# Two-layer recurrent mixer trunk with dense and routed expert feed-forward

A Trainium2 kernel in raw Bass, and a series of changes to it. Each change is traced through the code, then its result is given.

The kernel runs two mixer layers, a dense feed-forward block and a mixture of eight experts over 512 tokens, then a final norm. Weights arrive by DMA, the scalar engine makes a high part and the vector engine the remainder, and the tensor engine sums three products per block into PSUM banks. For the experts the pool engine scatters token rows into `h_sorted` by slot, and a run-time loop of trips loads two tiles, runs one expert's EU = 12 weight units and stores the result into `y_sorted`. At the end the pool engine gathers each token's two expert rows into the halves of `picked`, the vector engine weights and adds them, and the sync engine stores the normalised tiles. Every cross-engine order is a hand-counted semaphore; inside a trip the counts are written as multiples of the trip index `i`.

## The inputs

The reference program's inputs, by name, type and shape:

~~~text
x: float32 [1, 512, 1024]
c: float32 [1, 1024]
mix_norm: float32 [2, 1024]
mix_mod_w: float32 [2, 1024, 3072]
mix_mod_b: float32 [2, 3072]
w_in: float32 [2, 1024, 2560]
lru_conv_w: float32 [2, 4, 512]
lru_conv_b: float32 [2, 512]
lru_wa: float32 [2, 8, 64, 64]
lru_ba: float32 [2, 8, 64]
lru_wi: float32 [2, 8, 64, 64]
lru_bi: float32 [2, 8, 64]
lru_lambda: float32 [2, 512]
sc_conv_w: float32 [2, 3, 512]
gn_lru: float32 [2, 512]
gn_sc: float32 [2, 512]
w_out: float32 [2, 1024, 1024]
ffn_norm: float32 [2, 1024]
ffn_mod_w: float32 [2, 1024, 3072]
ffn_mod_b: float32 [2, 3072]
dense_w1: float32 [1, 1024, 2816]
dense_w3: float32 [1, 1024, 2816]
dense_w2: float32 [1, 2816, 1024]
router_w: float32 [1, 1024, 8]
router_b: float32 [1, 8]
exp_w1: float32 [1, 8, 1024, 1408]
exp_w3: float32 [1, 8, 1024, 1408]
exp_w2: float32 [1, 8, 1408, 1024]
final_norm: float32 [1024]
~~~

## The kernel

This version passes the check below. Parts that the changes do not touch are left out, as marked.

~~~python
from contextlib import ExitStack
import concourse.bass as bass
from concourse import mybir
F32 = mybir.dt.float32
F32R = mybir.dt.float32r
I32 = mybir.dt.int32
U32 = mybir.dt.uint32
ALU = mybir.AluOpType
ACT = mybir.ActivationFunctionType
AX = mybir.AxisListType
P = 128
EPS = 1e-6
LRU_C = 8.0
def trunk_kernel(nc, x, c, mix_norm, mix_mod_w, mix_mod_b, w_in, lru_conv_w, lru_conv_b, lru_wa, lru_ba,
                 lru_wi, lru_bi, lru_lambda, sc_conv_w, gn_lru, gn_sc, w_out, ffn_norm, ffn_mod_w,
                 ffn_mod_b, dense_w1, dense_w3, dense_w2, router_w, router_b, exp_w1, exp_w3, exp_w2,
                 final_norm, out):
    _, T, D = x.shape
    DEPTH = w_in.shape[0]
    K = D // P
    TT = T // P
    DL = lru_conv_w.shape[2]
    J = DL // P
    LT, ST = lru_conv_w.shape[1], sc_conv_w.shape[1]
    HD = lru_wa.shape[2]
    FF = dense_w1.shape[2]
    FB = FF // P
    assert T == 512 and K == 8 and J == 4 and HD * 2 == P and DEPTH == 2 and FB == 22
    E = router_w.shape[2]
    FE = exp_w1.shape[3]
    FEB = FE // P
    EG = 4
    EC = FE // EG
    assert E == 8 and FE % P == 0 and FE % EG == 0 and EC <= 512 and D == 1024
    MAX_TILES = 2 * T // P + E - 1
    MIN_TILES = 2 * T // P
    MAX_TRIPS = 2 * T // (2 * P) + E - 1
    TR = MAX_TRIPS + 1
    W2_CUT = [0, 3, 6, 9, FEB]
    WHOLE = [0] + [(g + 1) * EC // P for g in range(EG)]
    EU = 2 * EG + len(W2_CUT) - 1
    EUF = max(K * EC, 3 * D)
    RAWS = 4
    assert EU % RAWS == 0 and EU % 2 == 0 and max(b - a for a, b in zip(WHOLE, WHOLE[1:])) * P <= 512
    UF = 2048
    WIN_U = w_in.shape[2] // (2 * P)
    WOUT_U = D // (2 * P)
    UP_U = FB
    DOWN_U = 2 * K
    U_WIN, U_WOUT = [0, 0], [0, 0]
    U_WOUT[0] = WIN_U
    U_UP = U_WOUT[0] + WOUT_U
    U_DOWN = U_UP + UP_U
    U_WIN[1] = U_DOWN + DOWN_U
    U_WOUT[1] = U_WIN[1] + WIN_U
    U_END = U_WOUT[1] + WOUT_U
    MC = 3 * P
    MG = 3 * D // MC
    KH = K // 2
    with ExitStack() as ctx:
        def sem(name):
            return ctx.enter_context(nc.semaphore(name))
        top = [-(-nc.sbuf_base // 32) * 32]
        def at(name, shape, dt, offset):
            return nc.alloc_sbuf_tensor_at(name, shape, dt, offset=offset)
        def place(name, shape, dt=F32):
            size = 4
            for n in shape[1:]:
                size *= n
            t = at(name, shape, dt, top[0])
            top[0] += -(-size // 32) * 32
            assert top[0] <= nc.sbuf_usable_end, (name, top[0])
            return t
# ... lines 74 to 78 left out
        R_CW, R_CB, R_BA, R_BI, R_LAM, R_SW, R_GL, R_GS, R_C, R_FN, R_END = (
# ... lines 80 to 115 left out
        XPW = LT - 1 + T
# ... lines 117 to 124 left out
        CXW = ST - 1 + T
        cxpad = place("cxpad", [P, 2, CXW])
        csc = at("csc", [P, J, T], F32, area + 2 * 4 * K * T + 4 * 2 * J * P)
        hf = at("hf", [P, K, T], F32, area + 2 * 4 * K * T + 4 * 2 * J * P)
        rstd = at("rstd", [P, T], F32, area + 2 * 4 * K * T + 4 * 2 * J * P + 4 * K * T)
        xrow = at("xrow", [P, TT, D], F32, area)
        rows = at("rows", [P, 2, P], F32, area + 4 * TT * D)
        ZT = 2 * KH * MC // D
        ZEROS = -(-(MAX_TILES + 1) // ZT) + -(-(MAX_TILES + 1 - MIN_TILES) // ZT)
        top[0] = dense_at
        x_tok = place("x_tok", [P, TT, D])
        ht_hi = place("ht_hi", [P, K, 2 * P], F32R)
        ht_lo = place("ht_lo", [P, K, 2 * P], F32R)
        e_raw = place("e_raw", [P, RAWS, EUF])
        e_hi = place("e_hi", [P, 2, EUF], F32R)
# ... lines 140 to 163 left out
        h_sorted = nc.dram_tensor("h_sorted", ((MAX_TILES + 1) * P, D), F32)
        y_sorted = nc.dram_tensor("y_sorted", ((MAX_TILES + 1) * P, D), F32)
        banks = ctx.enter_context(nc.psum_tensor("banks", [P, 8, 512], F32))
        MODS_BANK = 7
        TOK_BANKS = (1, 2, 3, 7)
# ... lines 169 to 215 left out
        yh_done = sem("yh_done")
        yl_done = sem("yl_done")
        silu_done = sem("silu_done")
        prod_done = sem("prod_done")
        ah_done = sem("ah_done")
        al_done = sem("al_done")
        out_stored = [sem("out_stored0"), sem("out_stored1")]
        rw_loaded = sem("rw_loaded")
        iota_ready = sem("iota_ready")
        zeros_ready = sem("zeros_ready")
        zeros_stored = sem("zeros_stored")
        logits_done = sem("logits_done")
        tok_turned = sem("tok_turned")
# ... lines 229 to 245 left out
        hid_done = sem("hid_done")
        at_turned = sem("at_turned")
        at_hi_done = sem("at_hi_done")
        at_lo_done = sem("at_lo_done")
        y_read = sem("y_read")
        y_stored = sem("y_stored")
        trips_over = sem("trips_over")
        diag_ready = sem("diag_ready")
        row_done = sem("row_done")
        row_ready = sem("row_ready")
        picked_in = [sem("picked_in0"), sem("picked_in1")]
        mix_done = sem("mix_done")
        xo_ready = sem("xo_ready")
# ... lines 259 to 273 left out
        FH = FB // 2
        DOWN_F = FH * P
        def k_of(t, s, n=K):
            return t[:, s, 0:n * (UF // K if n == K else P)].rearrange("p (k n) -> p k n", k=n)
        def block_of(t, n):
            return t[:, bass.ds(n, 1), :].rearrange("p a t -> p (a t)")
        block = ctx.enter_context(nc.Block())
        @block.sync
        def _(sp):
            sp.dma_start(rows[0:24, 0, :], mod_b[0].rearrange("(r q) -> r q", q=P)).then_inc(rows_loaded, 16)
            for m in range(1, 4):
                sp.dma_start(rows[24 * m:24 * m + 24, 0, :],
# ... lines 286 to 290 left out
            for at_row, src in ((R_CW, lru_conv_w.rearrange("l t (r q) -> (l t r) q", q=P)),
# ... lines 292 to 299 left out
                                (R_FN, final_norm.rearrange("(r q) -> r q", q=P))):
                sp.dma_start(rows[at_row:at_row + src.shape[0], 1, :], src).then_inc(rows_loaded, 16)
            sp.dma_start(xrow[:], x[0].rearrange("(a p) d -> p a d", p=P)).then_inc(x_loaded, 16)
            def free(u):
                if not isinstance(u, int) or u >= 2:
                    sp.wait_ge(lo_done, u - 1)
            def load_cols(view, col, s, u):
                free(u)
                sp.dma_start(k_of(raw, s), view[:, :, bass.ds(col, 2 * P)]).then_inc(raw_loaded[s], 16)
            def mixer_loads(l):
                for s in range(2):
# ... lines 311 to 318 left out
            with sp.Fori(0, UP_U // 2) as g:
                for s in range(2):
                    free(g * 2 + (U_UP + s))
                    pair = raw[:, s, :].rearrange("p (w k n) -> p w k n", w=2, k=K)
                    for w, view in enumerate((w1_v, w3_v)):
                        sp.dma_start(pair[:, w], view[:, :, bass.ds(g * 2 * P + P * s, P)]).then_inc(raw_loaded[s], 16)
            with sp.Fori(0, K) as m:
                for s in range(2):
# ... lines 327 to 329 left out
            mixer_loads(1)
            sp.wait_ge(table_ready, 1)
            sp.wait_ge(zeros_stored, 16 * ZEROS)
            trips = sp.value_load(table[0:1, 3, 0:1], min_val=1, max_val=MAX_TRIPS)
            with sp.Fori(0, trips) as i:
                e = sp.value_load(table[0:1, 0, bass.ds(i, 1)], min_val=0, max_val=E - 1)
                for j in range(EU):
                    sp.wait_ge(e_lo_done, i * EU + (j + 1))
                    if j < 2 * EG:
                        view = e1_v if j % 2 == 0 else e3_v
                        src = view[bass.ds(e, 1), :, :, EC * (j // 2):EC * (j // 2 + 1)].rearrange("e p k n -> p (e k) n")
                        dst = e_raw[:, j % RAWS, 0:K * EC].rearrange("p (k n) -> p k n", k=K)
                    else:
                        f0, f1 = W2_CUT[j - 2 * EG], W2_CUT[j - 2 * EG + 1]
                        src = e2_v[bass.ds(e, 1), :, f0:f1, :].rearrange("e p f n -> p (e f) n")
                        dst = e_raw[:, j % RAWS, 0:(f1 - f0) * D].rearrange("p (f n) -> p f n", n=D)
                    sp.dma_start(dst, src).then_inc(e_loaded[j % RAWS], 16)
            for a in range(TT):
                sp.wait_ge(o_ready, a + 1)
                sp.dma_start(out[0, a * P:(a + 1) * P, :], mix[:, a % 2]).then_inc(out_stored[a % 2], 16)
            for n in range(2):
                sp.wait_ge(out_stored[n], 16 * TT // 2)
        @block.gpsimd
        def _(pool):
            made = [0]
            def make(ins):
                made[0] += 1
                ins.then_inc(const_ready, 1)
                pool.wait_ge(const_ready, made[0])
# ... lines 359 to 375 left out
            def mod_loads(m):
                view = mod_w[m].rearrange("(h k p) n -> p h k n", p=P, h=2)
                def load(g, h, n):
                    if n is not None:
                        pool.wait_ge(mod_step, n)
                    pool.dma_start(mod_buf[:, h], view[:, h, :, bass.ds(g * MC, MC)]).then_inc(mod_loaded[h], 16)
                if m == 0:
                    for h in range(2):
# ... lines 384 to 400 left out
            def pads(l):
                pool.wait_ge(hl_done, K * (2 * l + 1))
                nc.gpsimd.memset(xpad[:, :, 0:LT - 1], 0.0).then_inc(pad_ready, 1)
                pool.wait_ge(pad_ready, 2 * l + 1)
                nc.gpsimd.memset(cxpad[:, :, 0:ST - 1], 0.0).then_inc(pad_ready, 1)
                pool.wait_ge(pad_ready, 2 * l + 2)
# ... lines 407 to 412 left out
            pads(1)
            mod_loads(3)
            pool.wait_ge(mod_step, 8 * MG * 4)
            nc.gpsimd.memset(mod_buf[:], 0.0).then_inc(zeros_ready, 1)
            pool.wait_ge(zeros_ready, 1)
            zeros = mod_buf[:].rearrange("p h k n -> p (h k n)")
            for view, t0 in ((hs_v, 0), (ys_v, MIN_TILES)):
                for t in range(t0, MAX_TILES + 1, ZT):
                    n = min(ZT, MAX_TILES + 1 - t)
                    pool.dma_start(view[:, t:t + n, :], zeros[:, 0:n * D].rearrange("p (t d) -> p t d", t=n)
                                   ).then_inc(zeros_stored, 16)
            pool.wait_ge(zeros_stored, 16 * ZEROS)
            pool.wait_ge(slots_ready, 1)
            pool.wait_ge(tok_read, 2 * TT)
            for a in range(TT):
                for which in range(2):
                    pool.indirect_dma_start(
                        out=h_sorted.ap(), out_offset=bass.IndirectOffsetOnAxis(ap=slots_i[:, which, a:a + 1], axis=0),
                        in_=h_tok[:, a, :], in_offset=None).then_inc(sorted_stored, 16)
            pool.wait_ge(sorted_stored, 16 * 2 * TT)
            pool.wait_ge(table_ready, 1)
            def load_rows(i):
                t0 = pool.value_load(table[0:1, 1, bass.ds(i, 1)], min_val=0, max_val=MAX_TILES - 1)
                pool.dma_start(h_rows[:], hs_v[:, bass.ds(t0, 2), :]).then_inc(rows_in, 16)
            load_rows(0)
            trips = pool.value_load(table[0:1, 3, 0:1], min_val=1, max_val=MAX_TRIPS)
            with pool.Fori(0, trips) as i:
                pool.wait_ge(ht_turned, i * 4 + 4)
                load_rows(i + 1)
                pool.wait_ge(y_read, i + 2)
                t0 = pool.value_load(table[0:1, 1, bass.ds(i, 1)], min_val=0, max_val=MAX_TILES - 1)
                two = pool.value_load(table[0:1, 2, bass.ds(i, 1)], min_val=0, max_val=1)
                with pool.If(two > 0):
                    pool.dma_start(ys_v[:, bass.ds(t0, 2), :], y_rows[:]).then_inc(y_stored, 16)
                with pool.Else():
                    pool.dma_start(ys_v[:, bass.ds(t0, 1), :], y_rows[:, 0:1]).then_inc(y_stored, 16)
                pool.nop()
            pool.wait_ge(rows_in, trips * 16 + 16)
            pool.wait_ge(y_stored, trips * 16)
            pool.sem_inc(trips_over, 1)
            pool.wait_ge(trips_over, 1)
            for a in range(TT):
                if a >= 2:
                    pool.wait_ge(xo_ready, a - 1)
                for which in range(2):
                    pool.indirect_dma_start(
                        out=picked[:, a % 2, which, :], out_offset=None, in_=y_sorted.ap(),
                        in_offset=bass.IndirectOffsetOnAxis(ap=slots_i[:, which, a:a + 1], axis=0)
                    ).then_inc(picked_in[a % 2], 16)
        def stat_of(l, n):
            return 10 * l + n
        BASE = {}
# ... lines 465 to 470 left out
        PHASES = [("win0", U_WIN[0], WIN_U), ("wout0", U_WOUT[0], WOUT_U), ("up", U_UP, UP_U),
                  ("down", U_DOWN, DOWN_U), ("win1", U_WIN[1], WIN_U), ("wout1", U_WOUT[1], WOUT_U)]
        def unit_info(u):
            for name, first, n in PHASES:
                if first <= u < first + n:
                    per = 32 if name == "up" else 16
                    return BASE[name] + per * ((u - first) // 2 + 1), DOWN_F if name == "down" else UF
            return None
        @block.scalar
        def _(act):
            links = [0]
            def link(ins):
                links[0] += 1
                ins.then_inc(act_link, 1)
                act.wait_ge(act_link, links[0])
            def split(u, s, loaded=None, n=None):
                if loaded is None:
                    if u >= U_END:
                        return
                    loaded, n = unit_info(u)
                act.wait_ge(raw_loaded[s], loaded)
                if not isinstance(u, int) or u >= 2:
                    act.wait_ge(gemm_done, (u - 1) * 2)
                nc.scalar.activation(w_hi[:, s, 0:n], raw[:, s, 0:n], ACT.Copy).then_inc(hi_done, 1)
            act.sem_inc(proj_read, 4)
            act.wait_ge(par_ready, 2)
            nc.scalar.activation(silu_c[:], par2[:, R_C:R_C + K], ACT.Silu).then_inc(silu_ready, 1)
            link(nc.scalar.activation(small[:, 0], par2[:, R_LAM:R_LAM + 2 * J], ACT.Abs))
            nc.scalar.activation(small[:, 1], small[:, 0], ACT.Exp, scale=-1.0).then_inc(decay_step, 1)
            def square(n):
                act.wait_ge(x_upd, n + 1)
                if n >= 1:
                    act.wait_ge(ssq_acc, n)
                nc.scalar.activation(tmp_b[:], xT[:, n % K], ACT.Square).then_inc(sq_done, 1)
# ... lines 505 to 514 left out
                def modulate(k):
                    act.wait_ge(xr_ready, K * nth + k + 1)
                    nc.scalar.activation(hf[:, k], hf[:, k], ACT.Identity, bias=mods[:, nth, k:k + 1],
                                         scale=mod_gain[:, nth, k:k + 1]).then_inc(hf_done, 1)
# ... lines 519 to 524 left out
            def mixer(l):
# ... lines 526 to 560 left out
                def roots(pair):
                    for b in range(2):
                        act.wait_ge(v_ready, J * l + 2 * pair + b + 1)
                        nc.scalar.activation(tt[:, b], tt[:, b], ACT.Sqrt).then_inc(s_ready, 1)
                def group_squares(y, half, j):
                    n = 8 * l + 4 * half + j
                    act.wait_ge(y_ready, n + 1 if half else 8 * l + J)
                    if j >= 2:
                        act.wait_ge(stat_done, stat_of(l, 1 + 4 * half + j - 2) + 1)
                    elif half:
                        act.wait_ge(stat_done, stat_of(l, 1 + 2 + j) + 1)
                    nc.scalar.activation(tt[:, j % 2], y[:, j], ACT.Square).then_inc(ysq_done, 1)
                def group_root(half, j):
                    st = stat_of(l, 1 + 4 * half + j)
                    act.wait_ge(stat_done, st + 1)
                    if j >= 2:
                        act.wait_ge(yn_done, 8 * l + 4 * half + j - 1)
                    elif half:
                        act.wait_ge(yn_done, 8 * l + 2 + j + 1)
                    nc.scalar.activation(ta[:, j % 2], banks[:, 6 - st % 2], ACT.Sqrt, bias=eps[:]).then_inc(stat_read, 1)
                def group_hi(y, half, j):
                    n = 8 * l + 4 * half + j
                    act.wait_ge(yn_done, n + 1)
                    nc.scalar.activation(y_hi[:, 4 * half + j], y[:, j], ACT.Copy).then_inc(yh_done, 1)
# ... lines 585 to 610 left out
                    for i in range(2):
                        square(n0 + 2 * u + i)
                    split(U_WOUT[l] + u + 2, u % 2)
            def hidden(g, s, ahead):
                n = g * 2 + s
                act.wait_ge(gemm_done, (n + U_UP) * 2 + 1)
                act.wait_ge(prod_done, n)
                nc.scalar.activation(tmp_a[:], banks[:, 2 * s], ACT.Silu).then_inc(silu_done, 1)
                act.wait_ge(prod_done, n + 1)
                nc.scalar.activation(block_of(act_hi, n), tmp_b[:],
                                     ACT.Copy).then_inc(ah_done, 1)
                if ahead is None:
                    split(n + (U_UP + 2), s, BASE["up"] + 32 * (g + 2), UF)
                else:
                    split(ahead, s)
# ... lines 626 to 658 left out
            for which, t in enumerate((h_tok, x_tok)):
                for n in range(2 * TT):
                    m = 2 * TT * which + n
                    act.wait_ge(tok_turned, m + 1)
                    nc.scalar.activation(t[:, n // 2, 512 * (n % 2):512 * (n % 2) + 512], banks[:, TOK_BANKS[n % 4]],
                                         ACT.Copy).then_inc(tok_read, 1)
            def ht_split(i):
                for n in range(4):
                    bank = (4, 5, 0, 1)[n]
                    act.wait_ge(ht_turned, i * 4 + (n + 1))
                    nc.scalar.activation(ht_hi[:, 4 * (n % 2):4 * (n % 2) + 4, P * (n // 2):P * (n // 2) + P],
                                         banks[:, bank].rearrange("p (k n) -> p k n", k=4), ACT.Copy).then_inc(ht_hi_done, 1)
            def y_copy(n):
                for b in range(4):
                    ins = nc.scalar.activation(y_rows[:, b // 2, 512 * (b % 2):512 * (b % 2) + 512],
                                               banks[:, (6, 7, 2, 3)[b]], ACT.Copy)
                ins.then_inc(y_read, 1)
            def e_split(i, j):
                n = K * EC if j < 2 * EG else (W2_CUT[j - 2 * EG + 1] - W2_CUT[j - 2 * EG]) * D
                act.wait_ge(e_loaded[j % RAWS], i * (16 * EU // RAWS) + 16 * (j // RAWS + 1))
                act.wait_ge(e_used, i * EU + (j + 1))
                nc.scalar.activation(e_hi[:, j % 2, 0:n], e_raw[:, j % RAWS, 0:n], ACT.Copy).then_inc(e_hi_done, 1)
            def trip(i, tiles):
                def at_split(g):
                    f0, f1 = WHOLE[g], WHOLE[g + 1]
                    act.wait_ge(at_turned, i * EG + (g + 1))
                    for a in range(tiles):
                        ins = nc.scalar.activation(at_hi[:, f0:f1, P * a:P * a + P],
                                                   banks[:, 4 + a, 0:P * (f1 - f0)].rearrange("p (f n) -> p f n", n=P),
                                                   ACT.Copy)
                    ins.then_inc(at_hi_done, 1)
                e_split(i, 0)
                e_split(i, 1)
                act.wait_ge(e_used, i * EU + 2)
                y_copy(i)
                for j in range(EU - 2):
                    g = j // 2
                    if j < 2 * EG and j % 2 == 0:
                        act.wait_ge(e_used, i * EU + (j + 3))
                        act.wait_ge(hid_done, i * EG + g)
                        nc.scalar.activation(e_silu[:, 0:tiles], banks[:, 0:tiles, 0:EC], ACT.Silu).then_inc(e_silu_done, 1)
                    e_split(i, j + 2)
                    if j in (3, 5, 7):
                        at_split((j - 3) // 2)
                    if j == 8:
                        at_split(3)
                act.wait_ge(y_stored, i * 16)
                ht_split(i + 1)
            ht_split(0)
            trips = act.value_load(table[0:1, 3, 0:1], min_val=1, max_val=MAX_TRIPS)
            with act.Fori(0, trips) as i:
                two = act.value_load(table[0:1, 2, bass.ds(i, 1)], min_val=0, max_val=1)
                with act.If(two > 0):
                    trip(i, 2)
                with act.Else():
                    trip(i, 1)
                act.nop()
            act.wait_ge(e_used, trips * EU + 2)
            y_copy(trips)
            for which, t in enumerate((gate_row, gain_row)):
# ... lines 719 to 721 left out
            for a in range(TT):
                act.wait_ge(xo_ready, a + 1)
                nc.scalar.activation(mix[:, a % 2], x_tok[:, a], ACT.Square, accum_out=sums[:, 0, a:a + 1]).then_inc(osum_ready, 1)
                act.wait_ge(osum_ready, a + 1)
                nc.scalar.activation(sums[:, 1, a:a + 1], sums[:, 0, a:a + 1], ACT.Sqrt, bias=eps[:],
                                     scale=1.0 / D).then_inc(oroot_ready, 1)
        @block.vector
        def _(dve):
            links = [0]
            def link(ins):
                links[0] += 1
                ins.then_inc(vec_link, 1)
                dve.wait_ge(vec_link, links[0])
            def split(u, s, n=None):
                if n is None:
                    if u >= U_END:
                        return
                    n = unit_info(u)[1]
                dve.wait_ge(hi_done, u + 1)
                nc.vector.tensor_tensor(w_lo[:, s, 0:n], raw[:, s, 0:n], w_hi[:, s, 0:n].bitcast(F32),
                                        ALU.subtract).then_inc(lo_done, 1)
            def mod_group(n):
                dve.wait_ge(mod_mm, n)
                for h in range(2):
                    dve.wait_ge(mod_loaded[h], n * 16 + 16)
                    for k in range(KH):
                        i = KH * h + k
                        scalar = silu_c[:, i:i + 1]
                        if i == 0:
                            ins = nc.vector.tensor_scalar(mod_acc[:], mod_buf[:, h, k], scalar, None, ALU.mult)
                        else:
                            dve.wait_ge(mod_step, n * 8 + i)
                            ins = nc.vector.scalar_tensor_tensor(out=mod_acc[:], in0=mod_buf[:, h, k], scalar=scalar,
                                                                 in1=mod_acc[:], op0=ALU.mult, op1=ALU.add)
                        ins.then_inc(mod_step, 1)
            def mod_finish(m):
                dve.wait_ge(mod_mm, MG * (m + 1))
                link(nc.vector.tensor_tensor(mods[:, m], banks[:, MODS_BANK, 24 * m:24 * m + 24],
                                             par1[:, 24 * m:24 * m + 24], ALU.add))
                gain = 96 + (2 * K if m % 2 else 0) + K * (m // 2)
                nc.vector.scalar_tensor_tensor(out=mod_gain[:, m], in0=mods[:, m, K:2 * K], scalar=1.0,
                                               in1=par1[:, gain:gain + K], op0=ALU.add,
                                               op1=ALU.mult).then_inc(mods_ready, 1)
            def add_square(n):
                dve.wait_ge(sq_done, n + 1)
                if n % K == 0:
                    nc.vector.tensor_copy(tmp_a[:], tmp_b[:]).then_inc(ssq_acc, 1)
                else:
                    dve.wait_ge(ssq_acc, n)
                    nc.vector.tensor_tensor(tmp_a[:], tmp_a[:], tmp_b[:], ALU.add).then_inc(ssq_acc, 1)
# ... lines 772 to 782 left out
            def residual(n, m, bank, nth, count):
                dve.wait_ge(gemm_done, count)
                xm = block_of(xT, m)
                gate = mods[:, nth, bass.ds(m + 2 * K, 1)]
                nc.vector.scalar_tensor_tensor(out=xm, in0=banks[:, bank], scalar=gate, in1=xm,
                                               op0=ALU.mult, op1=ALU.add).then_inc(x_upd, 1)
                dve.wait_ge(x_upd, n + 1)
                dve.sem_inc(res_read, 1)
            dve.sem_inc(res_read, 4)
            dve.sem_inc(pair_read, 2)
            dve.wait_ge(rows_turned, 1)
            nc.vector.tensor_copy(par1[:], banks[:, 4, 0:PT1R]).then_inc(par_ready, 1)
            dve.wait_ge(rows_turned, 2)
            nc.vector.tensor_copy(par2[:], banks[:, 5, 0:R_END]).then_inc(par_ready, 1)
            for k in range(K):
                add_square(k)
            dve.wait_ge(silu_ready, 1)
# ... lines 800 to 832 left out
                def to_v(pair):
                    for b in range(2):
                        dve.wait_ge(ta_ready, 2 * (J * l + 2 * pair + b) + 2)
                        link(nc.vector.tensor_scalar(tr[:, b], tt[:, b], 1.0, None, ALU.add))
                        link(nc.vector.reciprocal(tr[:, b], tr[:, b]))
                        nc.vector.scalar_tensor_tensor(out=tt[:, b], in0=tt[:, b], scalar=2.0, in1=tr[:, b],
                                                       op0=ALU.mult, op1=ALU.mult).then_inc(v_ready, 1)
                        link(nc.vector.tensor_tensor(ti[:, b], ti[:, b], xc[:, 2 * pair + b], ALU.mult))
# ... lines 841 to 859 left out
                def group_norm(y, half, j):
                    st = stat_of(l, 1 + 4 * half + j)
                    gain = par2[:, (R_GS if half else R_GL) + J * l + j:(R_GS if half else R_GL) + J * l + j + 1]
                    dve.wait_ge(stat_read, st + 1)
                    link(nc.vector.reciprocal(ta[:, j % 2], ta[:, j % 2]))
                    dve.wait_ge(ysq_done, 8 * l + 4 * half + j + 1)
                    nc.vector.scalar_tensor_tensor(out=y[:, j], in0=y[:, j], scalar=gain, in1=ta[:, j % 2],
                                                   op0=ALU.mult, op1=ALU.mult).then_inc(yn_done, 1)
                def group_lo(y, half, j):
                    dve.wait_ge(yh_done, 8 * l + 4 * half + j + 1)
                    nc.vector.tensor_tensor(y_lo[:, 4 * half + j], y[:, j], y_hi[:, 4 * half + j].bitcast(F32),
                                            ALU.subtract).then_inc(yl_done, 1)
# ... lines 872 to 914 left out
                        mod_group(MG * m_next + 6 + u // 2)
                mod_finish(m_next)
            def hidden(g, s, ahead):
                n = g * 2 + s
                dve.wait_ge(gemm_done, (n + U_UP) * 2 + 2)
                dve.wait_ge(silu_done, n + 1)
                dve.wait_ge(ah_done, n)
                dve.wait_ge(al_done, n)
                nc.vector.tensor_tensor(tmp_b[:], banks[:, 2 * s + 1], tmp_a[:], ALU.mult).then_inc(prod_done, 1)
                dve.wait_ge(prod_done, n + 1)
                dve.sem_inc(pair_read, 1)
                dve.wait_ge(ah_done, n + 1)
                nc.vector.tensor_tensor(block_of(act_lo, n), tmp_b[:],
                                        block_of(act_hi, n).bitcast(F32),
                                        ALU.subtract).then_inc(al_done, 1)
                if ahead is None:
                    split(n + (U_UP + 2), s, UF)
                else:
                    split(ahead, s)
# ... lines 934 to 1045 left out
            link(nc.vector.tensor_tensor(pick_w[:, 1], pick_w[:, 0], e2, ALU.mult))
            def ht_split(i):
                for n in range(4):
                    bank = (4, 5, 0, 1)[n]
                    part = (slice(None), slice(4 * (n % 2), 4 * (n % 2) + 4), slice(P * (n // 2), P * (n // 2) + P))
                    dve.wait_ge(ht_hi_done, i * 4 + (n + 1))
                    nc.vector.tensor_tensor(ht_lo[part], banks[:, bank].rearrange("p (k n) -> p k n", k=4),
                                            ht_hi[part].bitcast(F32), ALU.subtract).then_inc(ht_lo_done, 1)
            def e_split(i, j):
                n = K * EC if j < 2 * EG else (W2_CUT[j - 2 * EG + 1] - W2_CUT[j - 2 * EG]) * D
                dve.wait_ge(e_hi_done, i * EU + (j + 1))
                nc.vector.tensor_tensor(e_lo[:, j % 2, 0:n], e_raw[:, j % RAWS, 0:n], e_hi[:, j % 2, 0:n].bitcast(F32),
                                        ALU.subtract).then_inc(e_lo_done, 1)
            def trip(i, tiles):
                def at_split(g):
                    f0, f1 = WHOLE[g], WHOLE[g + 1]
                    dve.wait_ge(at_hi_done, i * EG + (g + 1))
                    for a in range(tiles):
                        part = (slice(None), slice(f0, f1), slice(P * a, P * a + P))
                        ins = nc.vector.tensor_tensor(at_lo[part],
                                                      banks[:, 4 + a, 0:P * (f1 - f0)].rearrange("p (f n) -> p f n", n=P),
                                                      at_hi[part].bitcast(F32), ALU.subtract)
                    ins.then_inc(at_lo_done, 1)
                e_split(i, 0)
                e_split(i, 1)
                for j in range(EU - 2):
                    g = j // 2
                    e_split(i, j + 2)
                    if j < 2 * EG and j % 2 == 1:
                        dve.wait_ge(e_used, i * EU + (j + 3))
                        dve.wait_ge(e_silu_done, i * EG + (g + 1))
                        nc.vector.tensor_tensor(hid[:, 0:tiles, EC * g:EC * g + EC], banks[:, 2:2 + tiles, 0:EC],
                                                e_silu[:, 0:tiles], ALU.mult).then_inc(hid_done, 1)
                    if j in (3, 5, 7):
                        at_split((j - 3) // 2)
                    if j == 8:
                        at_split(3)
                ht_split(i + 1)
# ... lines 1084 to 1086 left out
            with dve.Fori(0, trips) as i:
# ... lines 1088 to 1092 left out
                dve.nop()
            dve.wait_ge(e_lo_done, trips * EU + RAWS)
            for k in range(K):
                nc.vector.tensor_scalar(diag[:, 0, k], ident[:], mods[:, 3, 2 * K + k:2 * K + k + 1], None,
# ... lines 1097 to 1100 left out
            def last_norm(a):
                dve.wait_ge(oroot_ready, a + 1)
                link(nc.vector.reciprocal(sums[:, 2, a:a + 1], sums[:, 1, a:a + 1]))
                if a == 0:
                    dve.wait_ge(row_ready, 4)
                nc.vector.scalar_tensor_tensor(out=mix[:, a % 2], in0=x_tok[:, a], scalar=sums[:, 2, a:a + 1],
                                               in1=gain_row[:], op0=ALU.mult, op1=ALU.mult).then_inc(o_ready, 1)
            for a in range(TT):
# ... lines 1109 to 1112 left out
                                                    in1=got[:, 0], op0=ALU.mult, op1=ALU.add))
                if a == 0:
                    dve.wait_ge(row_ready, 2)
                nc.vector.tensor_tensor(got[:, 0], got[:, 0], gate_row[:], ALU.mult).then_inc(mix_done, 1)
                dve.wait_ge(mix_done, a + 1)
                if a >= 2:
                    dve.wait_ge(out_stored[a % 2], 16 * (a // 2))
                nc.vector.tensor_tensor(x_tok[:, a], x_tok[:, a], got[:, 0], ALU.add).then_inc(xo_ready, 1)
                last_norm(a)
        @block.tensor
        def _(pe):
            def product(ps, hi, lo, x_hi, x_lo, start, stop):
                nc.tensor.matmul(ps, hi, x_hi, start=start, stop=False)
                nc.tensor.matmul(ps, hi, x_lo, start=False, stop=False)
                return nc.tensor.matmul(ps, lo, x_hi, start=False, stop=stop)
            def mod_sum(n):
                pe.wait_ge(mod_step, n * 8 + 8)
                for b in range(MC // P):
                    last = nc.tensor.matmul(banks[:, MODS_BANK, bass.ds(n * 3 + b, 1)], mod_acc[:, b * P:(b + 1) * P],
                                            ones[:], start=True, stop=True)
                last.then_inc(mod_mm, 1)
            def stat(st, matrix, values):
                if st >= 2:
                    pe.wait_ge(stat_read, st - 1)
                nc.tensor.matmul(banks[:, 6 - st % 2], matrix, values, start=True, stop=True).then_inc(stat_done, 1)
            def unit_of_two(u, s, x_hi, x_lo, bank, credit):
                pe.wait_ge(lo_done, u + 1)
                for i in range(2):
                    pe.wait_ge(*credit(i))
                    for k in range(K):
                        cols = slice(2 * P * k + P * i, 2 * P * k + P * i + P)
                        last = product(banks[:, bank + i], w_hi[:, s, cols], w_lo[:, s, cols], x_hi[:, k], x_lo[:, k],
                                       k == 0, k == K - 1)
                    last.then_inc(gemm_done, 1)
            pe.wait_ge(const_ready, 11)
            pe.wait_ge(rows_loaded, 16 * 16)
            nc.tensor.transpose(banks[:, 4, 0:PT1R], rows[0:PT1R, 0, :], ident[0:PT1R, 0:PT1R]).then_inc(rows_turned, 1)
            nc.tensor.transpose(banks[:, 5, 0:R_END], rows[0:R_END, 1, :], ident[0:R_END, 0:R_END]).then_inc(rows_turned, 1)
            pe.wait_ge(x_loaded, 16)
            for k in range(K):
                if k >= 4:
# ... lines 1154 to 1157 left out
            def norm(nth, st):
                pe.wait_ge(ssq_acc, K * (nth + 1))
                stat(st, mean_all[:], tmp_a[:])
# ... lines 1161 to 1168 left out
                def trip(q):
                    for s in range(2):
                        unit_of_two(q * 2 + (u0 + s), s, h_hi, h_lo, 2 * s,
                                    lambda i: (proj_read, q * 4 + (20 * l + 2 * s + i + 1)))
                    mod_sum(q + (MG * m_next + 1))
# ... lines 1174 to 1184 left out
                def group_stats(half, j):
                    pe.wait_ge(ysq_done, 8 * l + 4 * half + j + 1)
                    stat(stat_of(l, 1 + 4 * half + j), mean_head[:], tt[:, j % 2])
# ... lines 1188 to 1205 left out
            def up(n, s):
                pe.wait_ge(lo_done, n + (U_UP + 1))
                pe.wait_ge(pair_read, n + 1)
                for w in range(2):
                    for k in range(K):
                        cols = slice(P * (K * w + k), P * (K * w + k) + P)
                        last = product(banks[:, 2 * s + w], w_hi[:, s, cols], w_lo[:, s, cols], h_hi[:, k], h_lo[:, k],
                                       k == 0, k == K - 1)
                    last.then_inc(gemm_done, 1)
# ... lines 1215 to 1218 left out
                for s in range(2):
                    up(g * 2 + s, s)
                mod_sum(g + 2 * MG)
            with pe.Fori(MG, UP_U // 2) as g:
                for s in range(2):
                    up(g * 2 + s, s)
            pe.wait_ge(al_done, FB)
            with pe.Fori(0, K // 2) as mm:
                for i in range(2):
                    pe.wait_ge(res_read, mm * 2 + (8 + i + 3))
                    for h in range(2):
                        pe.wait_ge(lo_done, mm * 4 + (U_DOWN + 2 * i + h + 1))
                        for f in range(FH):
# ... lines 1232 to 1243 left out
            last.then_inc(logits_done, 1)
            def token_major(src, first, n):
                m = first + n
                if m >= 4:
                    pe.wait_ge(tok_read, m - 3)
                for q in range(4):
                    last = nc.tensor.transpose(banks[:, TOK_BANKS[n % 4], P * q:P * q + P],
                                               src[:, 4 * (n % 2) + q, P * (n // 2):P * (n // 2) + P], ident[:])
                last.then_inc(tok_turned, 1)
# ... lines 1253 to 1262 left out
            def turn_rows(i):
                pe.wait_ge(rows_in, i * 16 + 16)
                for n in range(4):
                    for q in range(4):
                        k = 4 * (n % 2) + q
                        last = nc.tensor.transpose(banks[:, (4, 5, 0, 1)[n], P * q:P * q + P],
                                                   h_rows[:, n // 2, P * k:P * k + P], ident[:])
                    last.then_inc(ht_turned, 1)
            def trip(i, tiles):
                def turn_hidden(g):
                    pe.wait_ge(hid_done, i * EG + (g + 1))
                    pe.wait_ge(at_lo_done, i * EG + g)
                    for a in range(tiles):
                        for q, f in enumerate(range(WHOLE[g], WHOLE[g + 1])):
                            last = nc.tensor.transpose(banks[:, 4 + a, P * q:P * q + P], hid[:, a, P * f:P * f + P], ident[:])
                    last.then_inc(at_turned, 1)
                pe.wait_ge(ht_lo_done, i * 4 + 4)
                for j in range(EU):
                    s = j % 2
                    pe.wait_ge(e_lo_done, i * EU + (j + 1 + RAWS))
                    if j < 2 * EG:
                        g, w = j // 2, j % 2
                        if w == 0:
                            pe.wait_ge(e_silu_done, i * EG + g)
                        else:
                            pe.wait_ge(hid_done, i * EG + g)
                            if g == 0:
                                pe.wait_ge(y_read, i + 1)
                        for a in range(tiles):
                            for k in range(K):
                                cols = slice(EC * k, EC * k + EC)
                                part = (slice(None), k, slice(P * a, P * a + P))
                                last = product(banks[:, 2 * w + a, 0:EC], ht_hi[part], ht_lo[part], e_hi[:, s, cols],
                                               e_lo[:, s, cols], k == 0, k == K - 1)
                    else:
                        if j == 2 * EG:
                            pe.wait_ge(y_read, i + 1)
                        f0, f1 = W2_CUT[j - 2 * EG], W2_CUT[j - 2 * EG + 1]
                        pe.wait_ge(at_lo_done, i * EG + (3 if j < 10 else 4))
                        for a in range(tiles):
                            for half in range(2):
                                for f in range(f0, f1):
                                    cols = slice(D * (f - f0) + 512 * half, D * (f - f0) + 512 * half + 512)
                                    part = (slice(None), f, slice(P * a, P * a + P))
                                    last = product(banks[:, (6, 2)[a] + half], at_hi[part], at_lo[part], e_hi[:, s, cols],
                                                   e_lo[:, s, cols], f == 0, f == FEB - 1)
                    last.then_inc(e_used, 1)
                    if j in (3, 5, 7):
                        turn_hidden((j - 3) // 2)
                    if j == 8:
                        turn_hidden(3)
                    if j == 9:
                        pe.wait_ge(at_lo_done, i * EG + EG)
                        turn_rows(i + 1)
            pe.sem_inc(e_used, 2)
            pe.wait_ge(sorted_stored, 16 * 2 * TT)
            pe.wait_ge(tok_read, 4 * TT)
            pe.wait_ge(table_ready, 1)
            turn_rows(0)
            trips = pe.value_load(table[0:1, 3, 0:1], min_val=1, max_val=MAX_TRIPS)
            with pe.Fori(0, trips) as i:
# ... lines 1324 to 1328 left out
                pe.nop()
            pe.wait_ge(y_read, trips + 1)
            for which in range(2):
                for k in range(K):
# ... lines 1333 to 1338 left out
INPUTS = ["x", "c", "mix_norm", "mix_mod_w", "mix_mod_b", "w_in", "lru_conv_w", "lru_conv_b", "lru_wa", "lru_ba",
# ... lines 1340 to 1342 left out
def kernel(**inputs):
# ... lines 1344 to 1348 left out
    args = {n: nc.dram_tensor(f"in_{n}", arrays[f"in_{n}"].shape, F32, kind="ExternalInput").ap() for n in INPUTS}
    out = nc.dram_tensor("out", arrays["in_x"].shape, F32, kind="ExternalOutput")
# ... lines 1351 to 1354 left out
~~~

## The check

Each version is built for the chip and then run in the instruction-level simulator with its race detector on. The run must end, and the outputs must be finite and agree with the reference within bounds. A version can fail by a data race (a PSUM bank conflict among them), a semaphore race, a deadlock, NaN or inf, wrong values, a read of memory that it has not written, or a refusal by the build. The simulator fills memory that was never written with NaN and refuses most reads of bytes that still belong to an earlier tile.

## Change 1, to the kernel above

~~~diff
--- before.py
+++ after.py
@@ -453,7 +453,7 @@
             pool.wait_ge(trips_over, 1)
             for a in range(TT):
                 if a >= 2:
-                    pool.wait_ge(xo_ready, a - 1)
+                    pool.wait_ge(mix_done, a - 1)
                 for which in range(2):
                     pool.indirect_dma_start(
                         out=picked[:, a % 2, which, :], out_offset=None, in_=y_sorted.ap(),
~~~

Before the gather for tile `a` refills its half of `picked`, the pool engine now waits for `mix_done` instead of `xo_ready`, with the count unchanged at `a - 1`. Two things are to be checked: whether `mix_done` at `a - 1` comes after the vector engine's last read of `picked[:, a % 2]` for tile `a - 2`, and whether `mix_done` rises exactly once per tile.

For each tile the vector engine ends with two instructions on the gathered rows. `nc.vector.tensor_tensor(got[:, 0], got[:, 0], gate_row[:], ALU.mult).then_inc(mix_done, 1)` scales them in place. After `dve.wait_ge(mix_done, a + 1)` comes `nc.vector.tensor_tensor(x_tok[:, a], x_tok[:, a], got[:, 0], ALU.add).then_inc(xo_ready, 1)`, which reads them again. `got` is the tile's half of `picked`, so the add is its last reader, and it starts only after `mix_done` has risen.

With a = 2, `pool.wait_ge(mix_done, a - 1)` asks for 1. Tile 0's multiply supplies that 1, and the same 1 releases tile 0's add. The gather with `which` = 0 then writes `picked[:, 0, 0, :]`, the rows that add is reading, and no semaphore stands between the two.

The second place is in order: `mix_done` rises once per tile, TT = 4 times, so `a - 1` does name tile `a - 2`. The event it marks comes one read too early, so the gather's write races the add.

Verdict: it fails with a data race.

Result: the version failed with a data race.

~~~text
RaceCondition: Single-core race (core 0)
WRITE(picked_118) without proper synchronization with prior op READ(picked_118) which is DVE instruction #1047, but this WRITE is only synchronized with DVE instructions through #1046. The current op is SDMA packets on SWDGE queue 0 (qPoolDynamic) engines 0,1,2,3,4,5,6,7,8,9,10,11,12,13,14,15 (#112 on engine 0).
Prior Instruction I-3774 : DVE TensorTensor wait:S[mix_done]>=1 out=[dt.float32@x_tok_99_set:[[4096, 128], [1, 1024]]] in=[dt.float32@x_tok_99_set:[[4096, 128], [1, 1024]], dt.float32@picked_118_set:[[4096, 128], [1, 1024]]] op=AluOpType.add  update:S[xo_ready]++1
[cut]
~~~

## Change 2, to the kernel above

~~~diff
--- before.py
+++ after.py
@@ -672,7 +672,9 @@
                 for b in range(4):
                     ins = nc.scalar.activation(y_rows[:, b // 2, 512 * (b % 2):512 * (b % 2) + 512],
                                                banks[:, (6, 7, 2, 3)[b]], ACT.Copy)
+                act_all[0] += 1
                 ins.then_inc(y_read, 1)
+            act_all = [0]
             def e_split(i, j):
                 n = K * EC if j < 2 * EG else (W2_CUT[j - 2 * EG + 1] - W2_CUT[j - 2 * EG]) * D
                 act.wait_ge(e_loaded[j % RAWS], i * (16 * EU // RAWS) + 16 * (j // RAWS + 1))
@@ -688,9 +690,9 @@
                                                    ACT.Copy)
                     ins.then_inc(at_hi_done, 1)
                 e_split(i, 0)
+                act.wait_ge(e_used, i * EU + 2)
                 e_split(i, 1)
-                act.wait_ge(e_used, i * EU + 2)
-                y_copy(i)
+                y_copy(i - 1 + 0 if False else i)
                 for j in range(EU - 2):
                     g = j // 2
                     if j < 2 * EG and j % 2 == 0:
@@ -702,7 +704,6 @@
                         at_split((j - 3) // 2)
                     if j == 8:
                         at_split(3)
-                act.wait_ge(y_stored, i * 16)
                 ht_split(i + 1)
             ht_split(0)
             trips = act.value_load(table[0:1, 3, 0:1], min_val=1, max_val=MAX_TRIPS)
~~~

The scalar engine's wait on `e_used` moves ahead of `e_split(i, 1)`, its wait on `y_stored` at the end of `trip` is removed, and an unused counter is added. Two things are to be checked: whether `e_used` reaches `i * EU + 2` without needing `e_split(i, 1)`, and whether `y_copy(i + 1)` overwrites `y_rows` only after the store of trip `i - 1` has read it.

`pe.sem_inc(e_used, 2)` starts the count at 2, and each trip adds EU = 12. So `i * EU + 2` is reached once trips 0 to i - 1 have used their units, and the scalar engine issued all the splits for those in earlier trips. `e_split(i, 1)` contains `act.wait_ge(e_used, i * EU + (j + 1))`, the same number for j = 1, so the moved wait adds no condition. The edited call evaluates to `y_copy(i)`.

`y_copy(i)` raises `y_read` to i + 1, which releases the store of trip i - 1 in pool iteration i - 1. Iteration i issues `load_rows(i + 1)` afterwards on the same queue. At the end of trip i, `ht_split(i + 1)` needs `turn_rows(i + 1)`, which waits for `rows_in` at 16 * (i + 2), the full count of i + 2 loads.

Both transfers span 128 partitions and so all 16 DMA engines. The Trainium skill, page "DMA: Bandwidth & Descriptors", states that when a later descriptor of one engine's queue completes, an earlier one has finished reading. The store has therefore read `y_rows` before `y_copy(i + 1)`.

Verdict: it passes the check.

Result: the version passed the check.

## Change 3, to the kernel above

~~~diff
--- before.py
+++ after.py
@@ -130,7 +130,7 @@
         xrow = at("xrow", [P, TT, D], F32, area)
         rows = at("rows", [P, 2, P], F32, area + 4 * TT * D)
         ZT = 2 * KH * MC // D
-        ZEROS = -(-(MAX_TILES + 1) // ZT) + -(-(MAX_TILES + 1 - MIN_TILES) // ZT)
+        ZEROS = -(-(MAX_TILES + 1) // ZT)
         top[0] = dense_at
         x_tok = place("x_tok", [P, TT, D])
         ht_hi = place("ht_hi", [P, K, 2 * P], F32R)
~~~

`ZEROS`, which sets the count awaited on `zeros_stored`, now covers only the zero stores to `h_sorted`, while the loop still issues those to `y_sorted` too. Two things are to be checked: whether `zeros_stored` at `16 * ZEROS` means every zero store to `h_sorted` has landed before the scatter, and whether the zero stores to `y_sorted` are ordered before the trips' stores there.

With T = 512 and E = 8, `MAX_TILES` is 15, `MIN_TILES` is 8 and `ZT` is 2 * 4 * 384 // 1024 = 3. The loop issues six stores through `hs_v` and three through `ys_v`, nine DMAs on `zeros_stored` with no wait between them, 144 counts in all. `ZEROS` is now 6, so `pool.wait_ge(zeros_stored, 16 * ZEROS)` passes at 96.

The Trainium skill, page "DMA: Bandwidth & Descriptors", states that each of 16 engines adds its own one and that they finish independently. Eight engines through all nine stores give 72, and eight through three stores give 24. That is 96 while three stores to `h_sorted` have not landed on half the engines. The wait can be met by different sets of stores, so zeros may land on rows the scatter has already placed.

For `y_sorted` the same 96 can be six finished stores to `h_sorted` with the other three still writing. The trips' stores there come after a further wait, on `sorted_stored`; the ambiguous wait comes before them.

Verdict: it fails with a semaphore race.

Result: the version failed with a semaphore race.

~~~text
SemaphoreRace: Pool (I-603) waits for semaphore $160 zeros_stored >= 96, which can be met by Pool (I-592) (incremented it to 16), Pool (I-593) (incremented it to 32), Pool (I-594) (incremented it to 48), Pool (I-595) (incremented it to 64), Pool (I-596) (incremented it to 80), Pool (I-597) (incremented it to 96) and also by Pool (I-595) (incremented it to 64), Pool (I-596) (incremented it to 80), Pool (I-597) (incremented it to 96), Pool (I-598) (incremented it to 112), Pool (I-599) (incremented it to 128), Pool (I-600) (incremented it to 144): on hardware the wait may pass after either.
~~~

## Change 4, to the kernel above

This one passes the check and is taken as given; later changes start from it.

~~~diff
--- before.py
+++ after.py
@@ -249,6 +249,7 @@
         at_lo_done = sem("at_lo_done")
         y_read = sem("y_read")
         y_stored = sem("y_stored")
+        y_free = sem("y_free")
         trips_over = sem("trips_over")
         diag_ready = sem("diag_ready")
         row_done = sem("row_done")
@@ -434,6 +435,7 @@
             def load_rows(i):
                 t0 = pool.value_load(table[0:1, 1, bass.ds(i, 1)], min_val=0, max_val=MAX_TILES - 1)
                 pool.dma_start(h_rows[:], hs_v[:, bass.ds(t0, 2), :]).then_inc(rows_in, 16)
+            pool.sem_inc(y_free, 1)
             load_rows(0)
             trips = pool.value_load(table[0:1, 3, 0:1], min_val=1, max_val=MAX_TRIPS)
             with pool.Fori(0, trips) as i:
~~~

## Change 5, on top of change 4

~~~diff
--- before.py
+++ after.py
@@ -449,8 +449,9 @@
                 with pool.Else():
                     pool.dma_start(ys_v[:, bass.ds(t0, 1), :], y_rows[:, 0:1]).then_inc(y_stored, 16)
                 pool.nop()
+                pool.wait_ge(y_stored, i * 16 + 16)
+                pool.sem_inc(y_free, 1)
             pool.wait_ge(rows_in, trips * 16 + 16)
-            pool.wait_ge(y_stored, trips * 16)
             pool.sem_inc(trips_over, 1)
             pool.wait_ge(trips_over, 1)
             for a in range(TT):
@@ -495,6 +496,8 @@
                     act.wait_ge(gemm_done, (u - 1) * 2)
                 nc.scalar.activation(w_hi[:, s, 0:n], raw[:, s, 0:n], ACT.Copy).then_inc(hi_done, 1)
             act.sem_inc(proj_read, 4)
+            act.sem_inc(ah_done, 1)
+            act.sem_inc(e_silu_done, 1)
             act.wait_ge(par_ready, 2)
             nc.scalar.activation(silu_c[:], par2[:, R_C:R_C + K], ACT.Silu).then_inc(silu_ready, 1)
             link(nc.scalar.activation(small[:, 0], par2[:, R_LAM:R_LAM + 2 * J], ACT.Abs))
@@ -616,9 +619,9 @@
             def hidden(g, s, ahead):
                 n = g * 2 + s
                 act.wait_ge(gemm_done, (n + U_UP) * 2 + 1)
-                act.wait_ge(prod_done, n)
+                act.wait_ge(prod_done, n + 1)
                 nc.scalar.activation(tmp_a[:], banks[:, 2 * s], ACT.Silu).then_inc(silu_done, 1)
-                act.wait_ge(prod_done, n + 1)
+                act.wait_ge(prod_done, n + 2)
                 nc.scalar.activation(block_of(act_hi, n), tmp_b[:],
                                      ACT.Copy).then_inc(ah_done, 1)
                 if ahead is None:
@@ -697,14 +700,14 @@
                     g = j // 2
                     if j < 2 * EG and j % 2 == 0:
                         act.wait_ge(e_used, i * EU + (j + 3))
-                        act.wait_ge(hid_done, i * EG + g)
+                        act.wait_ge(hid_done, i * EG + (g + 1))
                         nc.scalar.activation(e_silu[:, 0:tiles], banks[:, 0:tiles, 0:EC], ACT.Silu).then_inc(e_silu_done, 1)
                     e_split(i, j + 2)
                     if j in (3, 5, 7):
                         at_split((j - 3) // 2)
                     if j == 8:
                         at_split(3)
-                act.wait_ge(y_stored, i * 16)
+                act.wait_ge(y_free, i + 1)
                 ht_split(i + 1)
             ht_split(0)
             trips = act.value_load(table[0:1, 3, 0:1], min_val=1, max_val=MAX_TRIPS)
@@ -743,7 +746,7 @@
                 nc.vector.tensor_tensor(w_lo[:, s, 0:n], raw[:, s, 0:n], w_hi[:, s, 0:n].bitcast(F32),
                                         ALU.subtract).then_inc(lo_done, 1)
             def mod_group(n):
-                dve.wait_ge(mod_mm, n)
+                dve.wait_ge(mod_mm, n + 1)
                 for h in range(2):
                     dve.wait_ge(mod_loaded[h], n * 16 + 16)
                     for k in range(KH):
@@ -757,7 +760,7 @@
                                                                  in1=mod_acc[:], op0=ALU.mult, op1=ALU.add)
                         ins.then_inc(mod_step, 1)
             def mod_finish(m):
-                dve.wait_ge(mod_mm, MG * (m + 1))
+                dve.wait_ge(mod_mm, MG * (m + 1) + 1)
                 link(nc.vector.tensor_tensor(mods[:, m], banks[:, MODS_BANK, 24 * m:24 * m + 24],
                                              par1[:, 24 * m:24 * m + 24], ALU.add))
                 gain = 96 + (2 * K if m % 2 else 0) + K * (m // 2)
@@ -792,6 +795,8 @@
                 dve.sem_inc(res_read, 1)
             dve.sem_inc(res_read, 4)
             dve.sem_inc(pair_read, 2)
+            for first in (prod_done, al_done, hid_done, at_lo_done):
+                dve.sem_inc(first, 1)
             dve.wait_ge(rows_turned, 1)
             nc.vector.tensor_copy(par1[:], banks[:, 4, 0:PT1R]).then_inc(par_ready, 1)
             dve.wait_ge(rows_turned, 2)
@@ -920,12 +925,12 @@
                 n = g * 2 + s
                 dve.wait_ge(gemm_done, (n + U_UP) * 2 + 2)
                 dve.wait_ge(silu_done, n + 1)
-                dve.wait_ge(ah_done, n)
-                dve.wait_ge(al_done, n)
+                dve.wait_ge(ah_done, n + 1)
+                dve.wait_ge(al_done, n + 1)
                 nc.vector.tensor_tensor(tmp_b[:], banks[:, 2 * s + 1], tmp_a[:], ALU.mult).then_inc(prod_done, 1)
-                dve.wait_ge(prod_done, n + 1)
+                dve.wait_ge(prod_done, n + 2)
                 dve.sem_inc(pair_read, 1)
-                dve.wait_ge(ah_done, n + 1)
+                dve.wait_ge(ah_done, n + 2)
                 nc.vector.tensor_tensor(block_of(act_lo, n), tmp_b[:],
                                         block_of(act_hi, n).bitcast(F32),
                                         ALU.subtract).then_inc(al_done, 1)
@@ -1075,7 +1080,7 @@
                     e_split(i, j + 2)
                     if j < 2 * EG and j % 2 == 1:
                         dve.wait_ge(e_used, i * EU + (j + 3))
-                        dve.wait_ge(e_silu_done, i * EG + (g + 1))
+                        dve.wait_ge(e_silu_done, i * EG + (g + 2))
                         nc.vector.tensor_tensor(hid[:, 0:tiles, EC * g:EC * g + EC], banks[:, 2:2 + tiles, 0:EC],
                                                 e_silu[:, 0:tiles], ALU.mult).then_inc(hid_done, 1)
                     if j in (3, 5, 7):
@@ -1146,6 +1151,7 @@
                         last = product(banks[:, bank + i], w_hi[:, s, cols], w_lo[:, s, cols], x_hi[:, k], x_lo[:, k],
                                        k == 0, k == K - 1)
                     last.then_inc(gemm_done, 1)
+            pe.sem_inc(mod_mm, 1)
             pe.wait_ge(const_ready, 11)
             pe.wait_ge(rows_loaded, 16 * 16)
             nc.tensor.transpose(banks[:, 4, 0:PT1R], rows[0:PT1R, 0, :], ident[0:PT1R, 0:PT1R]).then_inc(rows_turned, 1)
@@ -1224,7 +1230,7 @@
             with pe.Fori(MG, UP_U // 2) as g:
                 for s in range(2):
                     up(g * 2 + s, s)
-            pe.wait_ge(al_done, FB)
+            pe.wait_ge(al_done, FB + 1)
             with pe.Fori(0, K // 2) as mm:
                 for i in range(2):
                     pe.wait_ge(res_read, mm * 2 + (8 + i + 3))
@@ -1272,8 +1278,8 @@
                     last.then_inc(ht_turned, 1)
             def trip(i, tiles):
                 def turn_hidden(g):
-                    pe.wait_ge(hid_done, i * EG + (g + 1))
-                    pe.wait_ge(at_lo_done, i * EG + g)
+                    pe.wait_ge(hid_done, i * EG + (g + 2))
+                    pe.wait_ge(at_lo_done, i * EG + (g + 1))
                     for a in range(tiles):
                         for q, f in enumerate(range(WHOLE[g], WHOLE[g + 1])):
                             last = nc.tensor.transpose(banks[:, 4 + a, P * q:P * q + P], hid[:, a, P * f:P * f + P], ident[:])
~~~

Several semaphores start at one with many of their waits raised to match, and `y_free`, raised after each trip's store completes, replaces the scalar engine's `y_stored` wait. Two things are to be checked: whether `y_free` at `i + 1` means trip `i - 1`'s store has finished, and whether every tensor-engine wait on `hid_done` and `at_lo_done` still covers the group it stands for.

Pool iteration i stores trip i's rows, waits for `y_stored` at `i * 16 + 16`, then adds one to `y_free`, which began at 1. So `y_free` at `i + 1` means i stores have finished, trip i - 1's among them. The last thing that store needs is `y_copy(i)` at the start of trip i, so the wait can be met.

`hid_done` and `at_lo_done` now begin at 1. `turn_hidden` was raised to `g + 2` and `g + 1`, but `pe.wait_ge(hid_done, i * EG + g)` before the products with `w` = 1 was not. In trip 0 at j = 3, g is 1 and the initial 1 meets it. The product writes banks 2 and 3, which the vector engine's multiply for group 0 reads as `banks[:, 2:2 + tiles, 0:EC]`. The `e_lo_done` wait covers the split of unit 3, which the vector engine issues just before that multiply.

The Trainium skill, page "PSUM — Partial Sum Buffer", forbids two engines on one bank and quadrant at once. The unraised `at_lo_done` waits are a further fault, from j = 9 on: the one before `turn_rows(i + 1)` no longer covers `at_split(3)`.

Verdict: it fails with a data race.

Result: the version failed with a data race.

~~~text
PsumBankConflict: PSUM bank conflict (core 0): PE WRITE(banks) and the earlier DVE READ(banks) both use PSUM bank 2, partitions 0-31, and nothing orders them: the earlier instruction is DVE instruction #820 and engine PE is only synchronized with DVE instructions through #819. Two engines may not access one 2048-byte PSUM bank within the same 32-partition quadrant at the same time, reads included and whether or not their bytes overlap (here partitions 0-127 on DVE and 0-127 on PE): the bank is one single-ported RAM per partition and the hardware does not arbitrate. On trn2 the NEFF runs to completion and NRT reports TRAINIUM_NC_ERROR_TYPE_PSUM_COLLISION (NRT_EXEC_COMPLETED_WITH_ERR, code 1004), a colliding read can return corrupted data and a colliding Activation or DVE write is mostly dropped; measured for every pairing of a PE write, an Activation read or write and a DVE read or write in one block, clean across quadrants and across banks. Order the two with a semaphore wait, or put them on different banks. (neuron-cc's scheduler fences such pairs, in a pass concourse does not run; Tile serializes the accesses to each PSUM bank.)
[cut]
~~~
